# A change to a kernel

A Trainium2 kernel in raw Bass. Each change is traced through the code before it is run; then its result is given, and at the end why.

## The inputs

From the reference program:

~~~python
D_MODEL = 1024
BATCH = 1
SEQ = 512
DEPTH = 1
HEAD_DIM = 64
N_ATTN_HEADS = 8
ATTN_WIDTH = N_ATTN_HEADS * HEAD_DIM
N_SGU_GROUPS = 8
SGU_GROUP_DIM = 64
SGU_WIDTH = N_SGU_GROUPS * SGU_GROUP_DIM
MIX_WIDTH = ATTN_WIDTH + SGU_WIDTH
IN_WIDTH = 3 * ATTN_WIDTH + 2 * SGU_WIDTH
DILATION_PATTERNS = ((128, 1), (512, 4), (2048, 16))
SGU_CHUNK = 128
ROPE_THETA = 500000.0
ROT_DIM = HEAD_DIM // 4
N_GROUPS = 4
EXPERTS_PER_GROUP = 8
TOP_K = 2
EXPERT_FF = 256
LN_EPS = 1e-5
NEG_INF = -1e30
DEEPNORM_ALPHA = (2 * DEPTH) ** 0.25
DEEPNORM_BETA = (8 * DEPTH) ** -0.25
DEPTH_2 = 2
GRID_W = 64
CTX_LEN = 256
N_EVEN = (DEPTH_2 + 1) // 2
N_ODD = DEPTH_2 // 2
EPS = 1e-6
ROPE_BASE = 10000.0
CHUNK = 128
Q_BLOCK = 128
RET_HEADS = 8
RET_DK = 64
RET_DV = 64
RET_WIDTH = RET_HEADS * RET_DV
SSD_HEADS = 8
SSD_HEADDIM = 64
SSD_INNER = SSD_HEADS * SSD_HEADDIM
SSD_GROUPS = 2
SSD_STATE = 128
SSD_CONV = 5
CONV_CH = SSD_INNER + 2 * SSD_GROUPS * SSD_STATE
MLA_HEADS = 16
def setup_inputs(seed=0):
    out = dict(first_inputs(seed))
    for name, value in second_inputs(seed + 1).items():
        if name != "x":
            out[name + "_2"] = value
    return out
def setup_inputs(seed=0):
    import zlib
    import numpy as np
    out = dict(_drawn_inputs(seed))
    spreads = {}
    factors = {'sgu_ln_b': 7.937,
     'b_group': 8.0,
     'b_expert': 8.0,
     'ssd_conv_b_2': 6.224,
     'ssd_d_2': 8.0,
     'ssd_norm_w_2': 8.0,
     'ret_gn_w_2': 8.0,
     'mla_q_norm_w_2': 8.0,
     'mla_kv_norm_w_2': 8.0,
     'final_norm_w_2': 2.79}
    for name, (base, spread) in spreads.items():
        noise = np.random.default_rng([zlib.crc32(name.encode()), seed]).standard_normal(out[name].shape)
        drawn = base * np.exp(spread * noise) if base else spread * noise
        out[name] = jnp.asarray(drawn.astype(out[name].dtype))
    for name, factor in factors.items():
        out[name] = (out[name] * factor).astype(out[name].dtype)
    return out
~~~

## The kernel

This version passes the check below. Parts that the changes do not touch are left out, as marked.

~~~python
import numpy as np
import concourse.bass as bass
from concourse import mybir
P = 128
F32 = mybir.dt.float32
F32R = mybir.dt.float32r
I32 = mybir.dt.int32
U32 = mybir.dt.uint32
NTILE = 24
ALU = mybir.AluOpType
ACT = mybir.ActivationFunctionType
AX = mybir.AxisListType.X
# ... lines 13 to 19 left out
def constants():
# ... lines 21 to 43 left out
    c = ((d >= 0) & (d <= 128)).astype(int) + ((d >= 0) & (d % 4 == 0)) + ((d >= 0) & (d % 16 == 0))
    lnc = np.array([-1e30, 0.0, np.log(2.0), np.log(3.0)], np.float32)[c]
# ... lines 46 to 58 stand in the diff
    xb_copy=("h1_T_copy", 8), cq_copy=("z_copy", 12), cqb_copy=("cq_copy", 4), ck_copy=("g_silu", 12), kp_copy=("conv_silu", 8),
    k_nope=("conv_raw", 16), scaled=("cond", 1),
# ... lines 61 to 66 left out
    pT_dve=("masked", 32), k_rope=("conv", 8), h2=("h1", 4), result=("h2", 4), combined=("logit", 4), selected=("chosen", 1),
    token_ids=("selected", 1), conv_w=("wsp_m", 1), log_a=("conv_w", 1), cums_used=("log_a", 1), neg_cum=("cums_used", 1))
class Lane:
    def __init__(self, e, own):
        self.e, self.own, self.passed, self.raised, self.tally, self.last = e, own, {}, {}, {}, None
    def wait_ge(self, sig, value):
        if value > 0 and sig.base + value > self.passed.get(sig.sem.name, 0):
            self.e.wait_ge(sig.sem, sig.base + value)
            self.passed[sig.sem.name] = sig.base + value
    def settle(self):
        if self.last:
            self.wait_ge(*self.last)
    def up(self, ins, sig):
        sig = sig or self.own
        assert sig.before is None or self.raised[sig.before[0]] == sig.before[1]
        n = self.raised[sig.name] = self.raised.get(sig.name, 0) + 1
        self.last = (sig, n)
        return ins.then_inc(sig.sem, 1)
    def tt(self, dst, a, b, op, inc=None):
        return self.up(self.e.tensor_tensor(dst, a, b, op), inc)
# ... lines 87 to 90 left out
    def stt(self, dst, a, s, b, op0, op1, inc=None):
        return self.up(self.e.scalar_tensor_tensor(dst, a, s, b, op0, op1), inc)
    def red(self, dst, a, op, neg=False, inc=None):
        return self.up(self.e.tensor_reduce(dst, a, AX, op, negate=neg), inc)
    def recip(self, dst, a, inc=None):
        return self.up(self.e.reciprocal(dst, a), inc)
    def copy(self, dst, src, inc=None):
        return self.up(self.e.tensor_copy(dst, src), inc)
    def fn(self, dst, src, f, inc=None, **kw):
        return self.up(self.e.activation(dst, src, f, **kw), inc)
    def cast(self, dst, src, inc=None):
        return self.up(self.e.copy(dst, src), inc)
    def mul(self, dst, src, by, inc=None):
        return self.up(self.e.mul(dst, src, by), inc)
    def acc(self, out, pairs, inc=None):
        for k, (l, r) in enumerate(pairs):
            ins = self.e.matmul(out, l, r, start=k == 0, stop=k == len(pairs) - 1)
        if inc:
            self.up(ins, inc)
    def each(self, outs, inc=None):
        for o, l, r in outs:
            ins = self.e.matmul(o, l, r, start=True, stop=True)
        if inc:
            self.up(ins, inc)
    def turns(self, pairs, ident, inc):
        for o, i_ in pairs:
            ins = self.e.transpose(o, i_, ident[0:i_.shape[0], 0:i_.shape[0]])
        self.up(ins, inc)
class Chain:
    def __init__(self, lane):
        self.lane = lane
    def tt(self, *a, **k):
        self.lane.settle()
        return self.lane.tt(*a, **k)
# ... lines 125 to 130 left out
    def red(self, *a, **k):
        self.lane.settle()
        return self.lane.red(*a, **k)
# ... lines 134 to 136 left out
    def copy(self, *a, **k):
        self.lane.settle()
        return self.lane.copy(*a, **k)
# ... lines 140 to 143 left out
    def __init__(self, name, sem, base, before=None):
        self.name, self.sem, self.base, self.before = name, sem, base, before
# ... lines 146 to 166 left out
def program(nc, A, out):
    S = Sems(nc, FOLLOWS)
# ... lines 169 to 171 left out
    PS = nc.alloc_psum_tensor("PS", [P, 4096], F32)
    def bk(i, n=512, at_=0):
        return PS[:, 512 * i + at_:512 * i + at_ + n]
    H, H_r = at("H", 0, 6144), at("Hr", 0, 6144, F32R)
    con, ada = at("con", 6144, 1436), at("ada", 7584, 192)
    gate, sm = at("gate", 7792, 2048), at("sm", 9840, 292)
# ... lines 178 to 180 left out
    MIX, MIXr = at("MIX", E0 + 6144, 6144), at("MIXr", E0 + 6144, 6144, F32R)
    R, X = at("R", E0 + 12288, 12288), at("X", E0 + 24576, 6144)
# ... lines 183 to 195 left out
    ident, ones, iot = C["ident"], C["ones"], C["iot"]
# ... lines 197 to 205 left out
    def piece(src, freed, hi=None):
        U.append(dict(src=src, k=src.shape[0] // P, n=src.shape[1], freed=freed, hi=hi, hi_free=None, ord=None))
# ... lines 208 to 230 left out
    W0 = A["ret_ssd_w_in_2"][0]
    WQK = len(U)
# ... lines 233 to 239 stand in the diff
        piece(W0[:, a:a + 256], done, hib[n % 2])
# ... lines 241 to 243 left out
    W1 = A["mla_w_in_2"][0]
    wuq, wukv = A["mla_w_uq_2"][0], A["mla_w_ukv_2"][0]
    def ffn_pieces(l):
# ... lines 247 to 258 left out
        for what, gs in st:
# ... lines 260 to 264 left out
            for g in gs:
                hi = wHP[l][(len(U) - FFN[l]) % 3]
                if what == "down":
                    piece(A["w_ffn_down_2"][l][256 * g:256 * g + 256, :], (S(f"down{l}"), n_dn), hi)
                else:
                    w = A["w_ffn_gate_2" if what == "gate" else "w_ffn_up_2"][l]
                    piece(w[:, 256 * g:256 * g + 256], (S(f"gu{l}"), n_gu), hi)
    ffn_pieces(0)
    MLA = len(U)
# ... lines 274 to 280 stand in the diff
        for b in range(3):
            piece(wuq[:, 768 * hf + 256 * b:768 * hf + 256 * b + 256], (S("uq"), 12 * hf + 12))
        piece(wukv[:, 1024 * hf:1024 * hf + 1024], (S("ukv"), 12 * hf + 12))
# ... lines 284 to 287 left out
    for n, u in enumerate(U):
        u["slot"], u["turn"] = n % 4, 16 * (n // 4 + 1)
# ... lines 290 to 298 left out
    def fetch(s, n, *after):
# ... lines 300 to 304 left out
        s.e.dma_start(cut(u, u["raw"]), u["src"].rearrange("(k p) n -> p k n", p=P)).then_inc(S(f"piece{u['slot']}").sem, 16)
    def landed(x, n):
        x.wait_ge(S(f"piece{U[n]['slot']}"), U[n]["turn"])
        return cut(U[n], U[n]["raw"])
# ... lines 309 to 327 left out
        a.fn(dst, src, f, inc=S("val"), **kw)
# ... lines 329 to 354 left out
        c.tt(x, x, b, ALU.add, inc=inc)
# ... lines 356 to 374 left out
    def ada_pe(p, c):
        if c < 24:
# ... lines 377 to 379 left out
            for i in range(2):
                for j in range(4):
                    k = 2 * j + i
                    ins = p.e.matmul(PS[32 * j:32 * j + 32, 512 * b:512 * b + 512], cTv[:, k, :], w[k // 4][:, k % 4, :], start=i == 0, stop=i == 1)
# ... lines 384 to 414 left out
    def begin_sp(s):
# ... lines 416 to 424 left out
        s.wait_ge(S("cond_T"), 1)
# ... lines 426 to 439 left out
    def begin_act(a):
        a.wait_ge(S("in"), 96)
        a.fn(cond, cond, ACT.Silu, inc=S("cond"))
        for k in range(8):
            a.wait_ge(S("x_T"), k + 1)
            a.cast(xH[:, k, :], bk((k + 1) % 8), inc=S("x_high"))
    def begin_dve(v):
        v.wait_ge(S("cond_T"), 1)
# ... lines 448 to 450 left out
        v.copy(bcol, bk(0, 96, 16), inc=S("bcol"))
# ... lines 452 to 477 left out
    qT = R[:, 0:2048].rearrange("p (k t) -> p k t", k=4)
    kT = R[:, 2048:4096].rearrange("p (k t) -> p k t", k=4)
    vt = R[:, 4096:6144].rearrange("p (t d) -> p t d", t=4)
    ut = R[:, 6144:8192].rearrange("p (t d) -> p t d", t=4)
# ... lines 482 to 490 left out
    def proj1_pe(p):
        p.wait_ge(S("x_low"), 8)
        def turn(i):
            p.wait_ge(S("roped1"), i + 1)
            p.wait_ge(S("qkT_copy"), i - 1)
            x = tmp[i % 2][:, 0:256]
            p.turns([(bk(6 + i % 2, 128, 128 * b), x[:, 128 * b:128 * b + 128]) for b in range(2)], ident, S("qk_T"))
# ... lines 498 to 522 left out
    def proj1_act(a):
        high(a, W_IN[0])
        for n in range(10):
# ... lines 526 to 530 left out
            for t in range(4):
# ... lines 532 to 536 left out
                a.wait_ge(S("proj1"), g + 1)
# ... lines 538 to 540 left out
                elif n < 8:
                    i = g - 16
                    a.wait_ge(S("qk_T"), i - 1)
# ... lines 544 to 552 left out
    def turned_act(a, i):
        a.wait_ge(S("qk_T"), i + 1)
# ... lines 555 to 557 left out
    def proj1_dve(v):
# ... lines 559 to 566 left out
        for n in range(10):
# ... lines 568 to 572 left out
            for t in range(4):
# ... lines 574 to 576 left out
                if n < 2:
                    v.wait_ge(S("proj1"), g + 1)
# ... lines 579 to 587 left out
            if n == 8:
                for h in range(2):
                    v.wait_ge(S("wsp_T"), h + 1)
                    v.copy(wspT[:, 4 * h:4 * h + 4, :], bk(6 + h).rearrange("p (g t) -> p g t", g=4), inc=S("wsp_copy"))
# ... lines 592 to 598 stand in the diff
    ADA_AT = range(6, 35, 8)
    def attn1_pe(p):
# ... lines 601 to 603 left out
        p.wait_ge(S("v_copy"), 8)
        p.wait_ge(S("ada_copy"), 16)
# ... lines 606 to 626 stand in the diff
                nk, x = units1[m][1] + 1, xb[m % 3]
                p.wait_ge(S("prob"), m + 1)
                p.wait_ge(S("prob_T_copy"), m - 1)
                p.turns([(bk(3 + m % 2, 128, 128 * b), x[:, 128 * b:128 * b + 128]) for b in range(nk)], ident, S("prob_T"))
# ... lines 631 to 633 left out
    def attn1_dve(v):
        c = 16
        for n in range(35):
            if n < 32:
# ... lines 638 to 640 left out
                v.wait_ge(S("score"), n + 1)
                v.wait_ge(S("prob_T"), n - 2)
# ... lines 643 to 646 left out
            if 1 <= n <= 32:
                w = 128 * units1[n - 1][1] + 128
                x, (m, l) = xb[(n - 1) % 3][:, 0:w], ml(n - 1)
                v.wait_ge(S("exp1"), n)
# ... lines 651 to 656 left out
    def attn1_act(a):
        a.wait_ge(S("gated"), 4)
        c = 16
        for n in range(35):
            if n < 32:
                w = 128 * units1[n][1] + 128
# ... lines 663 to 679 stand in the diff
                c += 1
    lnr = X[:, 1024:5120]
    wr = X[:, 0:288].rearrange("p (k n) -> p k n", k=8)
    br = X[:, 288:324]
    hT = MIX[:, 2048:6144].rearrange("p (k t) -> p k t", k=8)
    lg = X[:, 5120:5264].rearrange("p (t n) -> p t n", t=4)
    def out1_sp(s):
        s.wait_ge(S("masked"), 32)
# ... lines 688 to 692 left out
        for g in range(4):
            s.e.dma_start(wr[:, :, 4 + 8 * g:12 + 8 * g], A["w_expert"][0][g].rearrange("(k p) n -> p k n", p=P)).then_inc(S("in3").sem, 16)
# ... lines 695 to 701 stand in the diff
            p.turns([(bk(3 + k % 3, 128, 128 * t), mix1[:, t, 128 * k:128 * k + 128]) for t in range(4)], ident, S("mix_T"))
        p.wait_ge(S("mix_T_copy"), 4)
        def logits(t):
            p.wait_ge(S("h1"), t + 1)
            for b in range(2):
                p.wait_ge(S("h1_T_copy"), 2 * t + b - 1)
                p.turns([(bk(4 + b, 128, 128 * j), hl[:, t, 128 * (4 * b + j):128 * (4 * b + j) + 128]) for j in range(4)],
                        ident, S("h1_T"))
# ... lines 710 to 737 left out
    def out1_dve(v):
        def logit(t):
            v.wait_ge(S("logit_m"), t + 1)
# ... lines 741 to 781 left out
        p.acc(bk(1, 48), sel, inc=S("row_ids"))
# ... lines 783 to 789 left out
    def route_dve(v):
# ... lines 791 to 808 left out
        es, e1, o1, o2, kk8, e2 = (rt0[:, 96 + 32 * j:128 + 32 * j] for j in range(6))
# ... lines 810 to 825 left out
        c.tt(dd, m2, m1, ALU.subtract, inc=S("arg"))
# ... lines 827 to 831 left out
        v.wait_ge(S("logit_m"), 4)
        c.tt(v4d(A1), ohb, v8(o1).unsqueeze(2).to_broadcast([P, 4, 4, 8]), ALU.mult)
        c.tt(v4d(A2), ohb, v8(o2).unsqueeze(2).to_broadcast([P, 4, 4, 8]), ALU.mult)
        c.tt(AS, A1, A2, ALU.add, inc=S("chosen"))
# ... lines 836 to 891 left out
        v.ts(idx, bk(1, 48), 4096.0, None, ALU.add, inc=S("token_ids"))
# ... lines 893 to 899 stand in the diff
    sil, ab, abT = ([MIX[:, a_ + 256 * j:a_ + 256 * j + 256] for j in range(2)] for a_ in (0, 512, 1024))
    aT = AT[:, :].rearrange("p (k t) -> p k t", k=8)
    hgT = [aT[:, :, 128 * j:128 * j + 128] for j in range(2)]
    hnb0 = [aT[:, :, 256 + 128 * j:384 + 128 * j] for j in range(2)]
    hnb6 = [MIX[:, 2688:3712], MIX[:, 1152:2176]]
    TILES = [x for i in range(8) for x in (2 * i, 2 * i + 1, MORE_AT + i)]
    at_tile = {n: j for j, n in enumerate(TILES)}
    def expert_slot(n, r):
        return XSLOT[6 * (n % 2) + r if n < MORE_AT else 12 + r % 2][0]
    def more_ready(n, third_):
        return S("w_more"), 32 * (3 * (n - MORE_AT) + third_ + 1)
    def expert_piece(s, n, r):
        half = r // 2
        if n < 2:
            s.wait_ge(*XSLOT[6 * n + r][1])
        elif r < 4:
            s.wait_ge(S("up"), at_tile[n - 2] + 1)
# ... lines 917 to 922 left out
    def more_pieces(s, n, third_):
        if third_ == 1:
            s.wait_ge(S("up_half"), n - MORE_AT + 1)
        elif third_ == 2:
            s.wait_ge(S("up"), at_tile[n] + 1)
        elif n > MORE_AT:
            s.wait_ge(S("down"), 2 * at_tile[n - 1] + 2)
        else:
            s.wait_ge(*XSLOT[12][1])
# ... lines 932 to 958 left out
    def experts_pool(g):
# ... lines 960 to 965 left out
        for j in range(NTILE + 5):
            if j < NTILE:
                n = TILES[j]
                g.wait_ge(S("rows_T"), 2 * (j - 2))
# ... lines 970 to 980 left out
    def experts_pe(p):
# ... lines 982 to 988 left out
        def up(j, ks):
            n = TILES[j]
            for k in ks:
                for e in range(2):
                    w = expert_slot(n, 2 * (k // 4) + e).rearrange("p (k n) -> p k n", k=4)
                    ins = p.e.matmul(PS[64 * e:64 * e + 64, 512 * (2 + j % 2):512 * (3 + j % 2)],
                                     hgT[j % 2][:, k, 64 * e:64 * e + 64], w[:, k % 4, :], start=k == 0, stop=k == 7)
            p.up(ins, S("up" if ks[-1] == 7 else "up_half"))
        def down(j):
# ... lines 998 to 1001 left out
            for c in range(2):
                p.wait_ge(S(f"y_copy{c}"), j)
                for f in range(2):
                    for e in range(2):
                        ins = p.e.matmul(PS[64 * e:64 * e + 64, 512 * (5 + c):512 * (6 + c)],
# ... lines 1007 to 1035 left out
    def experts_act(a):
# ... lines 1037 to 1040 left out
        def rows(j):
            a.wait_ge(S("rows_T"), 2 * j + 1)
            a.wait_ge(S("up"), j - 1)
            a.cast(hgT[j % 2][:, 0:4, :], bk(0).rearrange("p (k t) -> p k t", k=4), inc=S("rowsA"))
        rows(0)
        for j in range(NTILE + 1):
            if j < NTILE:
                a.wait_ge(S("up"), j + 1)
# ... lines 1049 to 1063 left out
    def experts_dve(v):
        def rows(j):
            v.wait_ge(S("rows_T"), 2 * j + 2)
            v.wait_ge(S("up"), j - 1)
# ... lines 1068 to 1154 left out
    def qkv_pe(p):
        def project(i):
            w, t = G6[i]
            p.wait_ge(S("proj6_copy"), i - 3)
            p.wait_ge(S("tail_act"), 4 * TAIL_OF[t])
            p.wait_ge(S("tail_dve"), 4 * TAIL_OF[t])
            if w == "v":
                p.wait_ge(S("w_v"), 32)
                ws = [w_v[k // 4][:, k % 4, :] for k in range(8)]
            else:
                w0 = WQK + (2 if w == "k" else 0)
                pair = [landed(p, w0), landed(p, w0 + 1)]
                ws = [pair[k // 4][:, k % 4, :] for k in range(8)]
            p.acc(bk(i % 4), [(aT[:, k, 128 * t:128 * t + 128], ws[k]) for k in range(8)], inc=S("proj6"))
        def turn(i):
            m, x = T6.index(i), src6(i)
            p.wait_ge(*((S("roped6"), R6.index(i) + 1) if i in R6 else (S("proj6_copy"), i + 1)))
            p.wait_ge(S("qk6_copy"), m - 1)
            p.turns([(bk(4 + m % 2, 128, 128 * b), x[:, 128 * b:128 * b + 128]) for b in range(4)], ident, S("qk6_T"))
# ... lines 1174 to 1181 left out
        project(3)
        turn(2)
        project(4)
        tail(2)
        project(5)
        turn(3)
        tail(3)
        for i in range(6, 10):
# ... lines 1190 to 1210 stand in the diff
        def copy(i):
            w, t = G6[i]
            a.wait_ge(S("proj6"), i + 1)
            if i == 0:
                a.wait_ge(S("down"), 2 * NTILE)
                a.wait_ge(S("normed_T"), 4)
            if w == "q":
                m = [j for j in T6 if G6[j][0] == "q" and G6[j][1] % 2 == t % 2 and j < i]
                if m:
                    a.wait_ge(S("qk6_T"), T6.index(m[-1]) + 1)
                a.cast(qtmp[t % 2], bk(i % 4), inc=S("proj6_copy"))
            elif w == "k":
                a.mul(rk[:, t, :], bk(i % 4), 0.125, inc=S("proj6_copy"))
            else:
                if t < 4:
                    a.wait_ge(S("combined"), 4)
                a.cast(rv[:, t, :], bk(i % 4), inc=S("proj6_copy"))
        def turned(i):
# ... lines 1229 to 1231 left out
            a.wait_ge(S("qk6_T"), m + 1)
# ... lines 1233 to 1262 left out
        for i in range(10, 14):
            copy(i)
# ... lines 1265 to 1268 left out
        for i in range(14, 18):
# ... lines 1270 to 1276 stand in the diff
            v.wait_ge(S("scaled"), 4)
# ... lines 1278 to 1283 left out
            head_dve(v, t, hnb6[t % 2])
# ... lines 1285 to 1299 stand in the diff
    gnw, snw = X[:, 3072:3584], X[:, 3584:4096]
    def qkv_sp(s):
        for n in range(2):
            fetch(s, WQK + n, (S("down"), 2 * at_tile[15] + 2))
        for b in range(2):
            s.e.dma_start(w_v[b], W0[512 * b:512 * b + 512, 1024:1536].rearrange("(k p) n -> p k n", p=P)).then_inc(S("w_v").sem, 16)
        for n in range(2, 4):
            fetch(s, WQK + n, (S("down"), 2 * NTILE))
    def qkv_pool(g):
        for t in range(4):
            if t == 0:
# ... lines 1311 to 1316 stand in the diff
        g.wait_ge(S("h2"), 4)
        for dst, src in ((dl, row(A["ret_decay_logit_2"][0].rearrange("a h -> (a h)"), 16)),
                         (dtb, row(A["ssd_dt_bias_2"][0].rearrange("a h -> (a h)"), 16)),
                         (alog, row(A["ssd_a_log_2"][0].rearrange("a h -> (a h)"), 16)),
                         (dsk, row(A["ssd_d_2"][0], 8)), (cw[0:5, :], A["ssd_conv_w_2"][0]),
# ... lines 1322 to 1327 stand in the diff
    td = X[:, 2048:2176]
# ... lines 1329 to 1333 left out
        c.tt(u, x, u, ALU.min, inc=S("arg"))
        ask(v)
        c.ts(w, u, 1.0, None, ALU.add, inc=S("arg"))
# ... lines 1337 to 1346 left out
    def softplus_act(a, u, w, lw):
        answer(a, u, u, ACT.Exp)
        answer(a, lw, w, ACT.Ln)
    def decay_dve(v):
        v.wait_ge(S("params"), 128)
# ... lines 1352 to 1358 left out
        c.tt(WW, ET, CU, ALU.subtract, inc=S("arg"))
        ask(v)
        c.ts(sA, la, -1.0, None, ALU.mult)
        v.wait_ge(S("proj6"), 10)
        for h in range(8):
# ... lines 1364 to 1375 stand in the diff
        a.wait_ge(S("arg"), n + 1)
        a.fn(WW, WW, ACT.Exp)
# ... lines 1378 to 1384 stand in the diff
    Eb = X[:, 1024:2048].rearrange("p (h i) -> p h i", h=8)
# ... lines 1386 to 1481 left out
    def ret_pe(p):
# ... lines 1483 to 1490 left out
        p.wait_ge(S("proj6_copy"), 18)
        scan_pe(p, "_r", 0, rval, lambda t: [(128 * q, 128, rqT[:, q, 128 * t:128 * t + 128]) for q in range(4)],
                lambda t: [(128 * q, 128, rk[:, t, 128 * q:128 * q + 128]) for q in range(4)], prep, lambda i: None)
    def ret_act(a):
        def side(i):
            if i == 0:
                high(a, RET)
# ... lines 1498 to 1504 stand in the diff
        a.wait_ge(S("conv_w"), 1)
        scan_act(a, "_r", 0, lambda i: None, side)
    def ret_dve(v):
        def mixed(i):
            wv = Wb[i % 2].rearrange("p (h i) -> p h i", h=8)
            pair = lambda a_, j: a_.rearrange("p (g j) i -> p g j i", j=2)[:, :, j, :]
# ... lines 1511 to 1522 left out
        v.wait_ge(S("proj6_copy"), 18)
        v.wait_ge(S("qk6_T"), 12)
# ... lines 1525 to 1529 left out
    def gnorm_pe(p):
        p.wait_ge(S("a_low"), 8)
        p.wait_ge(S("conv_w"), 1)
# ... lines 1533 to 1537 left out
    def gnorm_act(a):
        answer(a, v48, v48, ACT.Sqrt)
        for n in range(2):
            high(a, RET + n + 1)
            for t in range(6):
                a.wait_ge(S("gproj"), 6 * n + t + 1)
                if n == 0 and t == 0:
                    a.wait_ge(S("kv_r"), 10)
                a.fn(sg[:, t, 256 * n:256 * n + 256], bk(4 + (6 * n + t) % 4, 256), ACT.Silu, inc=S("g_silu"))
    def gnorm_dve(v):
        v.wait_ge(S("kv_r"), 10)
# ... lines 1549 to 1585 left out
    def conv_pe(p):
# ... lines 1587 to 1589 left out
        p.wait_ge(S("y_copy_r"), 6)
        def turn(b):
            p.wait_ge(S("conv_silu"), b + 1)
            for j, (t0, nt) in enumerate(((0, 4), (4, 2))):
                p.wait_ge(S("xb_copy"), 2 * (b - 1) + j + 1)
                p.turns([(bk(4 + j, 128, 128 * q), CSRC(b)[:, 128 * (t0 + q):128 * (t0 + q) + 128]) for q in range(nt)],
                        ident, S("xb_T"))
# ... lines 1597 to 1610 left out
    def conv_act(a):
        a.wait_ge(S("params"), 128)
        a.fn(ea, alog, ACT.Exp, inc=S("exp_a"))
# ... lines 1614 to 1751 left out
    def ssd_pool(g):
# ... lines 1753 to 1762 left out
        g.wait_ge(S("kv_s"), 10)
# ... lines 1764 to 1790 left out
    def mix_pe(p):
        p.wait_ge(S("gated_r"), 6)
        p.wait_ge(S("y_copy_s"), 6)
# ... lines 1794 to 1796 left out
        def turn(k, j):
            t0, nt = ((0, 4), (4, 2))[j]
            i = 2 * k + j
            p.wait_ge(S("mixed_T_copy"), i - 3)
            p.turns([(bk(i % 4, 128, 128 * q), mx[:, t0 + q, 128 * k:128 * k + 128]) for q in range(nt)], ident, S("mixed_T"))
# ... lines 1802 to 1809 left out
    def mix_act(a):
        def turned(k, j):
            t0, nt = ((0, 4), (4, 2))[j]
# ... lines 1813 to 1859 left out
    def ffn_pe(p, l, oT_, first_w, end):
# ... lines 1861 to 1875 left out
        for m_, (what, gs, first) in enumerate(STEPS[l]):
            if m_ == 2:
                gates_pe(p, l, 5, l == 0, TMPS[l], (7,))
            if what != "down":
                g = gs[0]
                wh, wl = parts(p, first)
                for f in range(2):
                    fs = slice(128 * f, 128 * f + 128)
                    for j, (t0, ln) in enumerate(segs):
# ... lines 1885 to 1891 left out
                        if m_ == 0:
                            p.wait_ge(S(f"a_low{l}"), (t0 + ln) // 128)
# ... lines 1894 to 2036 left out
    hn1 = [R[:, 1024 * j:1024 * j + 1024] for j in range(3)]
    aT1 = AT1[:, :].rearrange("p (k t) -> p k t", k=8)
# ... lines 2039 to 2044 stand in the diff
    ckT = X[:, 3072:4608].rearrange("p (k t) -> p k t", k=2)
# ... lines 2046 to 2072 left out
    def query_act(a, t):
        if t < 4:
            a.wait_ge(S("cq_a"), t + 1)
# ... lines 2076 to 2083 left out
    def latent_pe(p):
# ... lines 2085 to 2090 left out
        def turn_q(t):
            for h, (k0, m) in enumerate(((0, 4), (4, 2))):
                p.wait_ge(S("cq_norm"), t + 1)
                p.wait_ge(S("cqT_copy"), 2 * (t - 1) + h + 1)
                p.turns([(bk(h, 128, 128 * j), cq[:, t, 128 * (k0 + j):128 * (k0 + j) + 128]) for j in range(m)], ident, S("cq_T"))
        def turn_k(i):
            t = CK[i]
            p.wait_ge(S("ck_norm"), i + 1)
            p.wait_ge(S("ckT_copy"), i - 1)
            p.turns([(bk(5 + i % 2, 128, 128 * j), ck[:, t, 128 * j:128 * j + 128]) for j in range(2)], ident, S("ck_T"))
        p.wait_ge(S("tail_dve"), 72)
        p.wait_ge(S("tail_act"), 72)
        for t in range(4):
            p.wait_ge(S("cq_copy"), 4)
            p.wait_ge(S("cqb_copy"), t - 1)
            p.acc(bk(2 + t % 2, 256), [(aT1[:, k, 128 * t:128 * t + 128], w[:, k, :]) for k in range(8)], inc=S("cq_b"))
            if t:
                turn_q(t - 1)
        w = landed(p, MLA + 3)
        for i, t in enumerate(CK):
            p.wait_ge(*((S("ck_copy"), i - 1) if i > 1 else (S("cqb_copy"), i + 3)))
            p.acc(bk(2 + i % 2, 256), [(aT1[:, k, 128 * t:128 * t + 128], w[:, k, :]) for k in range(8)], inc=S("ckv"))
            if i == 0:
                turn_q(3)
# ... lines 2115 to 2125 stand in the diff
        def head(x, n, r):
            a.settle()
            a.fn(junk[:, 0:n], x, ACT.Square, inc=S("square"), accum_out=r)
            answer(a, r, r, ACT.Sqrt)
        a.wait_ge(S("down0"), 72)
        for t in range(4):
            a.wait_ge(S("cq_b"), t + 1)
            a.cast(cq[:, t, 512:768], bk(2 + t % 2, 256), inc=S("cqb_copy"))
            head(cq[:, t, :], 768, rr2[:, t:t + 1])
        for i, t in enumerate(CK):
# ... lines 2136 to 2144 stand in the diff
        v.wait_ge(S("norm_w_T"), 1)
        v.copy(nw[:, 0:6], bk(4, 6))
        v.copy(nw[:, 6:8], bk(4, 2, 8))
# ... lines 2148 to 2171 left out
        for i, t in enumerate(CK):
            head(ck[:, t, :], 256, rr2[:, 4 + t:5 + t], S("ck_norm"))
            if i == 0:
                turned_q(3)
            else:
# ... lines 2177 to 2183 stand in the diff
        g.wait_ge(S("ac_low0"), 11)
        g.e.dma_start(nrm[0:6, 0:128], A["mla_q_norm_w_2"][0].rearrange("(k p) -> k p", p=P)).then_inc(S("norm_w").sem, 16)
# ... lines 2186 to 2189 left out
    qTm = R[0:96, 0:4096].rearrange("p (h t) -> p h t", h=8)
    kTm = R[0:96, 4096:10240].rearrange("p (h t) -> p h t", h=8)
    vm = AT1[:, 0:3072].rearrange("p (t d) -> p t d", t=6)
    qx = [R[:, 10240:11008], R[:, 11008:11776]]
    pb = [AT1[:, 3072:3840], AT1[:, 3840:4608], R[:, 10240:11008]]
    pTm = [Z[:, 4608:6144].rearrange("p (b q) -> p b q", b=3) for Z in (AT1, X)]
    oT = MIX1[:, 0:4096].rearrange("p (k t) -> p k t", k=8)
    SC = 96.0 ** -0.5
    units2 = [(h, t) for h in range(8) for t in range(4)]
    QK2 = [("q", t) for t in range(4)] + [("k", t) for t in range(6)]
# ... lines 2200 to 2209 stand in the diff
        def turn(i):
            what, t = QK2[i]
            n = 20 * hf + 2 * i
            x = qx[t % 2]
            if what == "q":
                p.wait_ge(S("q_rope"), 4 * hf + t + 1)
            else:
                p.wait_ge(S("k_nope"), 12 * hf + 2 * t + 2)
                p.wait_ge(S("k_rope"), 6 * hf + t + 1)
            for b in range(2):
                p.wait_ge(S("qk2_act"), n // 2)
                p.wait_ge(S("qk2_dve"), n // 2)
                p.turns([(PS[0:96, 512 * (6 + b) + 128 * j:512 * (6 + b) + 128 * j + 128],
                          x[:, 96 * (4 * b + j):96 * (4 * b + j) + 96]) for j in range(4)], ident, S("qk2_T"))
# ... lines 2224 to 2243 left out
        for n in range(35):
            if n < 32:
                h, t = units2[n]
                q = 32 * hf + n
                p.wait_ge(S("exp2"), q - 1)
                b = 2 * (n % 2)
                p.each([(bk(b), qTm[:, h, 128 * t:128 * t + 128], kTm[:, h, 0:512]),
# ... lines 2251 to 2262 stand in the diff
                p.wait_ge(S("prob2"), q + 1)
                for g in range(2):
                    p.wait_ge(S("pT_act" if g == 0 else "pT_dve"), q)
                    p.turns([(bk(4 + g, 128, 128 * b), x[:, 384 * g + 128 * b:384 * g + 128 * b + 128]) for b in range(3)], ident, S("p2_T"))
    def heads_act(a, hf):
        def turned(i):
# ... lines 2269 to 2271 left out
            a.wait_ge(S("qk2_T"), n + 1)
            a.cast(dT[:, 0:4, 128 * t:128 * t + 128], PS[0:96, 512 * 6:512 * 7].rearrange("p (h t) -> p h t", h=4), inc=S("qk2_act"))
        a.wait_ge(S("p2_T"), 64 * hf)
        for t in range(4):
            a.wait_ge(S("qk2_T"), 20 * hf + 2 * (t - 1) if t > 1 else 0)
# ... lines 2277 to 2282 left out
        for t in range(6):
            xk = qx[t % 2].rearrange("p (h d) -> p h d", h=8)
            a.wait_ge(S("qk2_T"), 20 * hf + 2 * (3 + t - 1))
# ... lines 2286 to 2291 left out
        for n in range(35):
            if n < 32:
# ... lines 2294 to 2297 left out
                a.wait_ge(S("p2_T"), 2 * (q - 2))
                a.fn(x, PS[:, 512 * b:512 * b + 768], ACT.Exp, inc=S("exp2"), bias=m, accum_out=l)
            if n >= 3 and units2[n - 3][1] == 3:
# ... lines 2301 to 2307 stand in the diff
                a.wait_ge(S("p2_T"), 2 * q + 1)
                a.wait_ge(S("o2"), 8 * hf + units2[n - 2][0])
                a.cast(pTm[0][:, :, 128 * t:128 * t + 128], bk(4, 384).rearrange("p (b q) -> p b q", b=3), inc=S("pT_act"))
    def heads_dve(v, hf):
        def turned(i):
# ... lines 2313 to 2315 left out
            v.wait_ge(S("qk2_T"), n + 2)
            v.copy(dT[:, 4:8, 128 * t:128 * t + 128], PS[0:96, 512 * 7:512 * 8].rearrange("p (h t) -> p h t", h=4), inc=S("qk2_dve"))
        for t in range(4):
            v.wait_ge(S("uq_copy"), 12 * hf + 3 * t + 3)
# ... lines 2320 to 2326 stand in the diff
                g = 2 * t + b
                v.wait_ge(S("k_nope"), 12 * hf + g + 1)
                v.copy(vm[:, t, 256 * b:256 * b + 256].rearrange("p (h d) -> p h d", h=4),
                       bk(3 + g % 3).rearrange("p (h d) -> p h d", h=4)[:, :, 64:128], inc=S("v_take"))
            v.settle()
            v.copy(xk[:, :, 64:96], kp[:, t, :].unsqueeze(1).to_broadcast([P, 8, 32]), inc=S("k_rope"))
            turned(3 + t)
        turned(9)
        for n in range(35):
            if n < 32:
                q = 32 * hf + n
                b = 2 * (n % 2)
                v.wait_ge(S("score2"), q + 1)
                v.wait_ge(S("exp2"), q - 7)
                v.red(ml(n)[0], PS[:, 512 * b:512 * b + 768], ALU.max, neg=True, inc=S("top2"))
            if 1 <= n <= 32:
                q = 32 * hf + n - 1
                x, (m, l) = pb[(n - 1) % 3], ml(n - 1)
                v.wait_ge(S("exp2"), q + 1)
# ... lines 2346 to 2348 left out
            if 2 <= n < 34:
                q = 32 * hf + n - 2
                t = units2[n - 2][1]
                v.wait_ge(S("p2_T"), 2 * q + 2)
                v.wait_ge(S("o2"), 8 * hf + units2[n - 2][0])
# ... lines 2354 to 2372 left out
    def tensor(e):
# ... lines 2374 to 2387 left out
        ffn_pe(p, 0, aT, RWO, next_pe)
# ... lines 2389 to 2395 stand in the diff
        a = Lane(e, S("own_act"))
# ... lines 2397 to 2495 left out
~~~

## The check

Each version is built for the chip and then run in the instruction-level simulator with its race detector on. The run must end, and the outputs must be finite and agree with the reference within bounds. A version can fail by a data race, a semaphore race, a deadlock, NaN or inf, wrong values, a read of memory that it has not written, or a refusal by the build. The simulator fills memory that was never written with NaN and refuses most reads of bytes that still belong to an earlier tile.

## Change 1, to the kernel above

~~~diff
--- before.py
+++ after.py
@@ -46,13 +46,13 @@
     lnc = lnc.reshape(4, P, S_).transpose(1, 0, 2).reshape(P, 4 * S_)
     return np.ascontiguousarray(pack), np.ascontiguousarray(lnc)
 FOLLOWS = dict(
-    score2=("score", 32), o2=("o", 8), p2_T=("prob_T", 32), qk6_T=("qk_T", 16), qk2_T=("qk6_T", 12), kv_s=("kv_r", 10),
+    score2=("score", 32), o2=("o", 4), p2_T=("prob_T", 32), qk6_T=("qk_T", 16), qk2_T=("qk6_T", 12), kv_s=("kv_r", 10),
     y_s=("y_r", 6), inter_s=("inter_r", 10), sc_s=("raw_r", 12), outp0=("out1", 8), outp1=("outp0", 12), gu0=("up", 24),
     gu1=("gu0", 88), down0=("down", 48), down1=("down0", 72), mixed_T=("mix_T", 4), conv_in=("gproj", 12), zproj=("conv_in", 16),
     uq=("cq_b", 4), ukv=("ckv", 6), xb_T=("h1_T", 8), cq_T=("xb_T", 12), ck_T=("wsp_T", 3), gate_m05=("gate_m02", 4),
     gate_m12=("gate_m05", 4), gate_m15=("gate_m12", 2), cum_s=("spatial", 4), row_ids=("ranks", 1), cums=("row_ids", 1),
-    conv_w_T=("cond_T", 1), norm_w_T=("conv_w_T", 1), cq_a=("dt_raw", 6), kpe=("logit_m", 4), rows_T=("x_T", 8), proj6=("proj1", 40),
-    y_copy_s=("y_copy_r", 6), exp2=("exp1", 32), o2_copy=("o_copy", 8), pT_act=("prob_T_copy", 32), gate05=("gate02", 4),
+    conv_w_T=("cond_T", 1), norm_w_T=("conv_w_T", 1), cq_a=("dt_raw", 2), kpe=("logit_m", 4), rows_T=("x_T", 8), proj6=("proj1", 40),
+    y_copy_s=("y_copy_r", 6), exp2=("exp1", 32), o2_copy=("o_copy", 4), pT_act=("prob_T_copy", 32), gate05=("gate02", 4),
     gate12=("gate05", 4), gate15=("gate12", 2), a_high=("x_high", 8), a_high0=("a_high", 8), a_high1=("a_high0", 6),
     gu_silu0=("silu", 24), gu_silu1=("gu_silu0", 44), ac_high0=("rowsA", 24), ac_high1=("ac_high0", 11), qk6_copy=("qkT_copy", 16),
     qk2_act=("qk6_copy", 12), proj6_copy=("act1", 32), uq_copy=("proj6_copy", 18), mixed_T_copy=("mix_T_copy", 4),
@@ -233,7 +233,7 @@
     pieces512(W0[:, 0:512], lambda c: (S("proj6"), 14))
     pieces512(W0[:, 512:1024], lambda c: (S("proj6"), 18))
     DT = len(U)
-    piece(W0[:, 3584:3600], (S("dt_raw"), 6))
+    piece(W0[:, 3584:3600], (S("dt_w"), 1))
     RET = len(U)
     for n, a in enumerate((1536, 1792, *range(2560, 3584, 256), 2048, 2304)):
         done = (S("gproj"), 6 * n + 6) if n < 2 else (S("conv_in"), 4 * n - 4) if n < 6 else (S("zproj"), 6 * n - 30)
@@ -274,7 +274,7 @@
     pieces512(W1[:, 0:512], lambda c: (S("cq_a"), 4))
     piece(W1[:, 512:768], (S("cq_b"), 4))
     piece(W1[:, 768:1024], (S("ckv"), 6))
-    piece(W1[:, 1024:1056], (S("kpe"), 6))
+    piece(W1[:, 1024:1056], (S("kpe"), 2))
     UQ = []
     for hf in range(2):
         UQ.append(len(U))
@@ -592,7 +592,8 @@
                 v.wait_ge(S("wsp_T"), 3)
                 v.copy(bsp, bk(6, 8), inc=S("wsp_copy"))
         gated(3)
-    units1 = [(h, t) for h in range(8) for t in range(4)]
+    units1 = [(2 * hp + e, t) for hp in range(4) for t in range(4) for e in range(2)]
+    probT = [ut, MIX[:, 2048:4096].rearrange("p (t d) -> p t d", t=4)]
     xb = tmp[0:3]
     mT = AT[:, 0:4096].rearrange("p (k t) -> p k t", k=8)
     ml = lambda n: (sm[:, 2 * (n % 8):2 * (n % 8) + 1], sm[:, 2 * (n % 8) + 1:2 * (n % 8) + 2])
@@ -606,21 +607,22 @@
         p.wait_ge(S("ada_add"), 15)
         c = 16
         for n in range(35):
-            if n < 32:
-                h, t = units1[n]
-                r0 = 64 * (h % 2)
-                p.wait_ge(S("masked"), n - 2)
-                p.each([(bk(n % 3, 128 * t + 128), qT[r0:r0 + 64, h // 2, 128 * t:128 * t + 128],
-                         kT[r0:r0 + 64, h // 2, 0:128 * t + 128])], inc=S("score"))
-            if n >= 3 and units1[n - 3][1] == 3:
-                h = units1[n - 3][0]
-                r0 = 64 * (h % 2)
+            if n < 32 and n % 2 == 0:
+                for m in (n, n + 1):
+                    h, t = units1[m]
+                    r0 = 64 * (h % 2)
+                    p.wait_ge(S("masked"), m - 2)
+                    p.each([(bk(m % 3, 128 * t + 128), qT[r0:r0 + 64, h // 2, 128 * t:128 * t + 128],
+                             kT[r0:r0 + 64, h // 2, 0:128 * t + 128])], inc=S("score"))
+            if n >= 3 and units1[n - 3][1] == 3 and units1[n - 3][0] % 2:
+                hp = units1[n - 3][0] // 2
                 p.wait_ge(S("prob_T_copy"), n - 2)
-                p.wait_ge(S("o_copy"), h)
-                po = PS[r0:r0 + 64, 512 * 5:512 * 6]
+                p.wait_ge(S("o_copy"), hp)
                 for b in range(4):
-                    ins = p.e.matmul(po[:, 128 * b:512], vt[:, b, 64 * h:64 * h + 64], ut[:, b, 128 * b:512],
-                                     start=b == 0, stop=b == 3)
+                    for e in range(2):
+                        h = 2 * hp + e
+                        ins = p.e.matmul(PS[64 * e:64 * e + 64, 512 * 5 + 128 * b:512 * 6], vt[:, b, 64 * h:64 * h + 64],
+                                         probT[e][:, b, 128 * b:512], start=b == 0, stop=b == 3)
                 p.up(ins, S("o"))
             if 2 <= n < 34:
                 m = n - 2
@@ -663,17 +665,16 @@
                 x, (m, l) = xb[n % 3], ml(n)
                 a.wait_ge(S("top"), n + 1)
                 a.fn(x[:, 0:w], x[:, 0:w], ACT.Exp, inc=S("exp1"), bias=m, accum_out=l)
-            if n >= 3 and units1[n - 3][1] == 3:
-                h = units1[n - 3][0]
-                r0 = 64 * (h % 2)
-                a.wait_ge(S("o"), h + 1)
-                a.cast(mT[r0:r0 + 64, h // 2, :], PS[r0:r0 + 64, 512 * 5:512 * 6], inc=S("o_copy"))
+            if n >= 3 and units1[n - 3][1] == 3 and units1[n - 3][0] % 2:
+                hp = units1[n - 3][0] // 2
+                a.wait_ge(S("o"), hp + 1)
+                a.cast(mT[:, hp, :], bk(5), inc=S("o_copy"))
             if 2 <= n < 34:
                 m = n - 2
                 h, t = units1[m]
                 a.wait_ge(S("prob_T"), m + 1)
-                a.wait_ge(S("o"), h)
-                a.cast(ut[:, 0:t + 1, 128 * t:128 * t + 128], bk(3 + m % 2, 128 * t + 128).rearrange("p (b q) -> p b q", b=t + 1),
+                a.wait_ge(S("o"), h // 2)
+                a.cast(probT[h % 2][:, 0:t + 1, 128 * t:128 * t + 128], bk(3 + m % 2, 128 * t + 128).rearrange("p (b q) -> p b q", b=t + 1),
                        inc=S("prob_T_copy"))
             if n in ADA_AT:
                 ada_act(a, c)
@@ -695,7 +696,7 @@
         s.e.dma_start(br[:, 0:4], row(A["b_group"][0], 4)).then_inc(S("in3").sem, 16)
         s.e.dma_start(br[:, 4:36], row(A["b_expert"][0].rearrange("g e -> (g e)"), 32)).then_inc(S("in3").sem, 16)
     def out1_pe(p):
-        p.wait_ge(S("o_copy"), 8)
+        p.wait_ge(S("o_copy"), 4)
         p.wait_ge(S("prob_T_copy"), 32)
         for k in range(4):
             p.wait_ge(S("mix_T_copy"), k - 2)
@@ -893,7 +894,7 @@
     third = [gate[:, :], X[:, 1024:3072]]
     XSLOT = [(HIw[:, 0:2048], (S("proj1"), 40)), (HIw[:, 2048:4096], (S("proj1"), 40)), (gate[:, :], (S("ada_row"), 16)),
              (R[:, 8192:10240], (S("spatial"), 4))]
-    XSLOT += [(R[:, a_:a_ + 2048], (S("o"), 8)) for a_ in (0, 2048, 4096, 6144, 10240)]
+    XSLOT += [(R[:, a_:a_ + 2048], (S("o"), 4)) for a_ in (0, 2048, 4096, 6144, 10240)]
     XSLOT += [(X[:, 1024:3072], (S("h1"), 4))] + [(ring[:, a_:a_ + 2048], (S("ada_row"), 24)) for a_ in (4096, 6144, 0, 2048)]
     hg = [MIX[:, 4096:5120], MIX[:, 5120:6144], X[:, 0:1024]]
     yo = [MIX[:, 2048:3072], MIX[:, 3072:4096]]
@@ -1190,21 +1191,24 @@
             project(i)
             if i == 6:
                 turn(5)
-        for i in range(10, 14):
+        for i in range(10, 18):
             project(i)
             if i > 10:
                 turn(i - 1)
-        w = landed(p, DT)
-        p.wait_ge(S("proj6_copy"), 14)
-        for t in range(6):
-            p.acc(bk(6 + t % 2, 16, 16 * (t // 2)), [(aT[:, k, 128 * t:128 * t + 128], w[:, k, :]) for k in range(8)], inc=S("dt_raw"))
-        p.wait_ge(S("params"), 128)
-        p.turns([(bk(7, 6, 256 + 6 * b), cw[:, 128 * b:128 * b + 128]) for b in range(8)], ident, S("conv_w_T"))
-        turn(13)
-        for i in range(14, 18):
-            project(i)
-            if i > 14:
-                turn(i - 1)
+            if i == 14:
+                p.wait_ge(S("dt_w"), 1)
+                for b, (t0, ln) in ((6, (0, 512)), (7, (512, 256))):
+                    for r in range(2):
+                        for j in range(4):
+                            ins = p.e.matmul(PS[32 * j:32 * j + 32, 512 * b:512 * b + ln], dtw[:, 2 * j + r, :], aT[:, 2 * j + r, t0:t0 + ln],
+                                             start=r == 0, stop=r == 1)
+                    p.up(ins, S("dt_raw"))
+            if i == 15:
+                p.wait_ge(S("params"), 128)
+                p.wait_ge(S("dt_copy"), 2)
+                p.wait_ge(S("sel32"), 1)
+                p.each([(bk(6, 16, 16 * t), dts[:, 128 * t:128 * t + 128], sel32[:, 0:16]) for t in range(6)], S("dt_sel"))
+                p.turns([(bk(6, 6, 256 + 6 * b), cw[:, 128 * b:128 * b + 128]) for b in range(8)], ident, S("conv_w_T"))
         turn(17)
     TAIL_OF = {4: 1, 5: 2, 0: 3, 1: 4, 2: 5, 3: 6}
     def qkv_act(a):
@@ -1270,7 +1274,12 @@
             copy(i)
             if i > 14:
                 turned(i - 1)
+            if i == 15:
+                for b, (t0, ln) in ((6, (0, 512)), (7, (512, 256))):
+                    a.wait_ge(S("dt_raw"), b - 5)
+                    a.cast(dts[:, t0:t0 + ln], bk(b, ln), inc=S("dt_copy"))
         turned(17)
+        softplus_act(a, X[:, 5632:5728], X[:, 5728:5824], sm[:, 32:128])
     def qkv_dve(v):
         def one(t):
             ca, cb = cmb[2 * (t % 2):2 * (t % 2) + 2]
@@ -1285,15 +1294,20 @@
         for t in range(4):
             one(t)
             tail_dve(v, 6, aT[:, :, 128 * t:128 * t + 128], 0, 0, 1, t)
+        v.red(sel32, ident.rearrange("p (j n) -> p n j", n=32), ALU.add, inc=S("sel32"))
         for i in range(10, 14):
             roped(v, i)
         decay_dve(v)
         for i in range(14, 18):
             roped(v, i)
+        dt_dve(v)
     def roped(v, i):
         w, t = G6[i]
         v.wait_ge(S("proj6_copy"), i + 1)
         rope(v, src6(i), 8, 64, 0, 32, cR[:, t, :], sR[:, t, :], u5, v5, S("roped6"))
+    dtw = MIX[:, 3712:3968].rearrange("p (k n) -> p k n", k=8)
+    dts = X[:, 2176:2944]
+    sel32 = sm[:, 224:256]
     pr = X[:, 4096:4160]
     dl, dtb, alog, dsk = pr[:, 0:16], pr[:, 16:32], pr[:, 32:48], pr[:, 48:56]
     cw = MIX[0:6, 0:1024]
@@ -1311,6 +1325,7 @@
                 g.wait_ge(S("y_kept0"), 16 * 12)
                 g.wait_ge(S("y_kept1"), 16 * 12)
                 g.wait_ge(S("down"), 2 * NTILE)
+                g.up(g.e.memset(MIX[:, 3712:3968], 0.0), None)
             g.wait_ge(S("combined"), t - 1)
             for s_ in range(2):
                 g.e.dma_start(cmb[2 * (t % 2) + s_], yd[S_ * s_ + 128 * t:S_ * s_ + 128 * t + 128, :]).then_inc(S(f"gathered{t}").sem, 16)
@@ -1322,6 +1337,8 @@
                          (cw[5:6, :], A["ssd_conv_b_2"][0].rearrange("(a n) -> a n", a=1)),
                          (gnw, row(A["ret_gn_w_2"][0], 512)), (snw, row(A["ssd_norm_w_2"][0], 512))):
             g.e.dma_start(dst, src).then_inc(S("params").sem, 16)
+        g.settle()
+        g.copy(dtw[:, :, 0:16], landed(g, DT), inc=S("dt_w"))
     la, sA, sB = X[:, 4160:4176], X[:, 4176:4192], X[:, 4192:4208]
     CU, WW, ET = X[:, 4208:4224], X[:, 4224:4240], X[:, 4240:4256]
     Dr = X[:, 1024:2048].rearrange("p (h i) -> p h i", h=8)
@@ -1364,12 +1381,12 @@
             c.ts(td, C["dm"], la[:, h:h + 1], None, ALU.mult)
             c.stt(Dr[:, h, :], C["dm"], sA[:, 8 + h:9 + h], td, ALU.mult, ALU.min, inc=S("arg") if h == 7 else None)
         ask(v)
-        for t in range(6):
-            v.wait_ge(S("dt_raw"), t + 1)
-            v.tt(dt[:, t, :], bk(6 + t % 2, 16, 16 * (t // 2)), dtb, ALU.add, inc=S("dt_sum"))
+    def dt_dve(v):
+        v.wait_ge(S("dt_sel"), 1)
+        v.tt(dt, bk(6, 96).rearrange("p (t n) -> p t n", t=6), dtb.unsqueeze(1).to_broadcast([P, 6, 16]), ALU.add)
         softplus_dve(v, fl(dt), 96, X[:, 5632:5728], X[:, 5728:5824], sm[:, 32:128], sm[:, 128:224])
         v.wait_ge(S("conv_w_T"), 1)
-        v.copy(X[:, 4256:4304], bk(7, 48, 256), inc=S("conv_w"))
+        v.copy(X[:, 4256:4304], bk(6, 48, 256), inc=S("conv_w"))
     def decay_act(a):
         softplus_act(a, sA, sB, sm[:, 0:16])
         n = count(a, "val")
@@ -1378,7 +1395,6 @@
         a.fn(ET, ET, ACT.Exp)
         a.fn(CU, CU, ACT.Exp, inc=S("val"))
         answer(a, X[:, 1024:2048], X[:, 1024:2048], ACT.Exp)
-        softplus_act(a, X[:, 5632:5728], X[:, 5728:5824], sm[:, 32:128])
     mx = MIX[:, :].rearrange("p (t d) -> p t d", t=6)
     vh = lambda a: a.rearrange("p (h d) -> p h d", h=8)
     Wb = [X[:, 2048:3072], X[:, 0:1024]]
@@ -1498,7 +1514,7 @@
             elif i <= 8:
                 if i == 1:
                     a.wait_ge(S("h2_kept"), 64)
-                    a.wait_ge(S("dt_raw"), 6)
+                    a.wait_ge(S("dt_raw"), 2)
                     a.wait_ge(S("proj6"), 18)
                 a.cast(aH[:, i - 1, :], aT[:, i - 1, :], inc=S("a_high"))
         a.wait_ge(S("params"), 128)
@@ -2039,6 +2055,7 @@
     cq = R[:, 3072:6144].rearrange("p (t d) -> p t d", t=4)
     nrm = MIX1[:, 4800:6144]
     nw, rr2, junk = nrm[:, 256:264], nrm[:, 264:284], nrm[:, 284:1052]
+    kps = junk
     ck = MIX1[:, 3072:4608].rearrange("p (t d) -> p t d", t=6)
     kp = MIX1[:, 4608:4800].rearrange("p (t d) -> p t d", t=6)
     cqT = X[:, 0:3072].rearrange("p (k t) -> p k t", k=6)
@@ -2115,11 +2132,17 @@
             else:
                 turn_k(i - 1)
         w = landed(p, MLA + 4)
-        for t in range(6):
-            p.wait_ge(*((S("kp_copy"), t - 1) if t > 1 else (S("ck_copy"), t + 5)))
-            p.acc(bk(2 + t % 2, 32), [(aT1[:, k, 128 * t:128 * t + 128], w[:, k, :]) for k in range(8)], inc=S("kpe"))
-            if t == 0:
-                turn_k(5)
+        p.wait_ge(S("ck_copy"), 6)
+        for b, (t0, ln) in ((2, (0, 512)), (3, (512, 256))):
+            for r in range(2):
+                for j in range(4):
+                    ins = p.e.matmul(PS[32 * j:32 * j + 32, 512 * b:512 * b + ln], w[:, 2 * j + r, :], aT1[:, 2 * j + r, t0:t0 + ln],
+                                     start=r == 0, stop=r == 1)
+            p.up(ins, S("kpe"))
+        turn_k(5)
+        p.wait_ge(S("kp_raw"), 2)
+        p.wait_ge(S("cqT_copy"), 8)
+        p.each([(bk(4, 32, 32 * t), kps[:, 128 * t:128 * t + 128], sel32) for t in range(6)], S("kp_sel"))
     CK = [4, 5, 0, 1, 2, 3]
     def latent_act(a):
         tail_act(a, 1, aT1[:, :, 640:768], 1, 0, 1, 5)
@@ -2136,9 +2159,12 @@
             a.wait_ge(S("ckv"), i + 1)
             a.cast(ck[:, t, :], bk(2 + i % 2, 256), inc=S("ck_copy"))
             head(ck[:, t, :], 256, rr2[:, 4 + t:5 + t])
-        for t in range(6):
-            a.wait_ge(S("kpe"), t + 1)
-            a.cast(kp[:, t, :], bk(2 + t % 2, 32), inc=S("kp_copy"))
+        for b, (t0, ln) in ((2, (0, 512)), (3, (512, 256))):
+            a.wait_ge(S("kpe"), b - 1)
+            a.settle()
+            a.cast(kps[:, t0:t0 + ln], bk(b, ln), inc=S("kp_raw"))
+        a.wait_ge(S("kp_sel"), 1)
+        a.cast(kp, bk(4, 192).rearrange("p (t d) -> p t d", t=6), inc=S("kp_copy"))
         gates_act(a, 1, 2, False, (7,))
     def latent_dve(v):
         tail_dve(v, 0, aT1[:, :, 640:768], 1, 0, 1, 5)
@@ -2177,7 +2203,7 @@
                 turned_k(i - 1)
         turned_k(5)
         for t in range(4):
-            v.wait_ge(S("kp_copy"), t + 1)
+            v.wait_ge(S("kp_copy"), 1)
             rope(v, kp[:, t, :], 1, 32, 0, 16, cM[:, t, :], sM[:, t, :], uM, vM, S("kp_rope"))
     def latent_pool(g):
         g.wait_ge(S("down0"), 72)
@@ -2200,10 +2226,10 @@
     def heads_pe(p, hf):
         if hf == 0:
             gates_pe(p, 1, 2, False, GS1, (7,))
-            p.wait_ge(S("kp_copy"), 6)
+            p.wait_ge(S("kp_copy"), 1)
             p.wait_ge(S("cqT_copy"), 8)
         p.wait_ge(S("ckT_copy"), 6)
-        p.wait_ge(S("o2_copy"), 8 * hf)
+        p.wait_ge(S("o2_copy"), 16 * hf)
         p.wait_ge(S("exp2"), 32 * hf)
         p.wait_ge(S("pT_act"), 32 * hf)
         p.wait_ge(S("pT_dve"), 32 * hf)
@@ -2251,12 +2277,14 @@
                         (bk(b + 1, 256), qTm[:, h, 128 * t:128 * t + 128], kTm[:, h, 512:768])], inc=S("score2"))
             if n >= 3 and units2[n - 3][1] == 3:
                 h = units2[n - 3][0]
-                r0 = 64 * (h % 2)
                 p.wait_ge(S("pT_act"), 32 * hf + n - 2)
                 p.wait_ge(S("pT_dve"), 32 * hf + n - 2)
-                p.wait_ge(S("o2_copy"), 8 * hf + h)
-                p.acc(PS[r0:r0 + 64, 512 * 6:512 * 7], [(vm[:, b, 64 * h:64 * h + 64], pTm[b // 3][:, b % 3, :]) for b in range(6)],
-                      inc=S("o2"))
+                p.wait_ge(S("o2_copy"), 2 * (8 * hf + h))
+                for b in range(6):
+                    for e in range(2):
+                        ins = p.e.matmul(PS[64 * e:64 * e + 64, 512 * 6:512 * 6 + 256], vm[:, b, 64 * h:64 * h + 64],
+                                         pTm[b // 3][:, b % 3, 256 * e:256 * e + 256], start=b == 0, stop=b == 5)
+                p.up(ins, S("o2"))
             if 2 <= n < 34:
                 q = 32 * hf + n - 2
                 x = pb[(n - 2) % 3]
@@ -2301,7 +2329,8 @@
                 h = units2[n - 3][0]
                 r0, hh = 64 * (h % 2), 8 * hf + h
                 a.wait_ge(S("o2"), hh + 1)
-                a.cast(oT[r0:r0 + 64, hh // 2, :], PS[r0:r0 + 64, 512 * 6:512 * 7], inc=S("o2_copy"))
+                for e in range(2):
+                    a.cast(oT[r0:r0 + 64, hh // 2, 256 * e:256 * e + 256], PS[64 * e:64 * e + 64, 512 * 6:512 * 6 + 256], inc=S("o2_copy"))
             if 2 <= n < 34:
                 q = 32 * hf + n - 2
                 t = units2[n - 2][1]
@@ -2320,7 +2349,7 @@
             rope(v, qx[t % 2], 8, 96, 64, 16, cM[:, t, :], sM[:, t, :], uM, vM, S("q_rope"))
             if t:
                 turned(t - 1)
-        v.wait_ge(S("kp_copy"), 6)
+        v.wait_ge(S("kp_copy"), 1)
         for t in range(6):
             xk = qx[t % 2].rearrange("p (h d) -> p h d", h=8)
             for b in range(2):
@@ -2389,7 +2418,7 @@
         latent_pe(p)
         heads_pe(p, 0)
         heads_pe(p, 1)
-        p.wait_ge(S("o2_copy"), 16)
+        p.wait_ge(S("o2_copy"), 32)
         p.wait_ge(S("exp2"), 64)
         ffn_pe(p, 1, oT, MWO, nothing)
     def scalar(e):
~~~

### Trace

1. Hunks in order.
   - FOLLOWS: bases for `o2`, `o2_copy` and `cq_a`.
   - The DT piece is freed by `dt_w`, the rope-key piece by `kpe` 2.
   - `units1` is reordered; `probT` adds MIX[2048:4096].
   - attn1 PE and ACT: scores in pairs, one `o` per head pair in bank 5.
   - `XSLOT` and out1 counts.
   - qkv: `dtw`, `dts`, `sel32`, banks 6 and 7, `dt_raw` 2, `dt_copy`, `dt_sel`; the softplus moves.
   - Pool: memset and copy into `dtw`.
   - latent: `kps`, banks 2, 3 and 4, `kp_raw`, `kp_sel`, `kp_copy` 1.
   - heads: `o2` as two column halves, `o2_copy` doubled.

2. Bases. PE raises `o` where `units1[n - 3]` has t=3 and odd h: n = 10, 18, 26, 34, four times. ACT raises `o_copy` under the same test, four times. `dt_raw` is raised for b=6 and b=7, twice. The three constants match the assertion in `up`. The new names show no FOLLOWS entry; the rest of that dict is left out.

3. Scores in pairs: can m=n+1 deadlock? At n=0 the waits are on -2 and -1, so none. At n=10, m=10 waits `masked` 8 and m=11 waits `masked` 9, that is unit 8. DVE masks unit 8 after `score` 9, issued by PE at n=8, and `prob_T` 6, from the turn of unit 5 at n=7. Both precede PE's n=10. Bank 11%3=2 was last unit 8's, whose reading `masked` 9 closes. At n=30, m=31 waits 29 in the same manner. No cycle.

4. `probT` reuse. Units 0 to 7 belong to hp=0. At n=10 PE waits `prob_T_copy` 8 (ACT reached it at n=9), emits `o`, then turns unit 8. ACT at n=10 waits `o` 1, copies bank 5, then waits `a.wait_ge(S("o"), h // 2)` = 1 before unit 8's overwrite. The last pair at n=34 waits `prob_T_copy` 32 and `o_copy` 3. Columns read for b are 128b:512, exactly those written by t ≥ b; no unwritten byte is read. The two heads write quadrants 0-1 and 2-3 of bank 5, and the Trainium skill's PSUM page limits a start flag's clearing to the quadrants written, so the interleaved groups stand.

5. MIX[2048:4096]: can it hold live data? Shown later users include `hT`, `yo` and `hnb6`, all after attention in PE order or behind `y_kept`. An earlier occupant read by the projections would be ordered through PE before `prob_T`. ACT also waits `gated` 4. The layout of the gating stage is left out; no printed line puts another live buffer there.

6. `dtw`. Pool memsets MIX[3712:3968] after `y_kept0/1` 192 and `down` 48, so `yo` (3072:4096) is drained; `hnb6[0]` ends at 3712. Later `g.settle()` and the copy of the landed [P,8,16] piece raise `dt_w`. PE waits `dt_w` 1, so columns 16:32 are zeros and 0:16 weights. DT takes the slot of WQK, freed at `proj6` 14; PE needs it only after project(14). Pool's waits on `combined` and `h2` 4 belong to earlier DVE work. No cycle.

7. dt arithmetic. For j=0..3 and r=0,1, k=2j+r covers 0..7; quadrant j holds two k terms. `sel32` sums ident over j, giving 1 where p%32 = n. `dts` transposed times `sel32[:, 0:16]` sums the four quadrants for each token. All 768 `dts` columns are written (512 plus 256) before `dt_copy` 2. Values agree.

8. Progress at i=14 and 15. PE does turn(13), dt; project(15), turn(14), then waits `dt_copy` 2. ACT's copy(15) needs `proj6` 16 and turned(14) needs a turn already issued; then it casts both banks. turn(14) needs roped(14), after `decay_dve`, which no longer waits on dt. ACT answers that decay before copy(14); the dt softplus is now last on both engines, so `arg` and `val` keep their order.

9. Bank 6: DVE reads columns 0:96 after `dt_sel`, while PE transposes `cw` to 256:304. Is that a collision? roped(17) precedes `dt_dve` on DVE and waits `proj6_copy` 18, hence project(17), issued by PE after those transposes. The skill says matmuls complete in program order, so the read comes after them.

10. The moved block loses an order, though. Previously turn(17) came after DVE's dt and `conv_w` reads, through roped(17). Now PE can enter `ret_pe` with `dt_dve` still reading bank 6. `ret_pe` shows `proj6_copy` 18 and the bodies of `scan_pe` and `prep` are left out, so its banks are unseen. `gnorm_pe`, which fills banks 4 to 7, waits `conv_w` 1, and that closes the visible writer.

11. Other lifetimes. `dts` X[2176:2944] lies beyond `td` (2048:2176); `Wb[0]` overlaps it but is written by DVE after `dt_sel`, if DVE writes it as in `mixed`. `sel32` sm[224:256] lies past softplus's 128:224 and `ml`'s 0:16; other `sm` users are left out.

12. Rope key. kpe waits `ck_copy` 6 for banks 2 and 3. `kps` aliases `junk`; ACT's `a.settle()` waits the last Sqrt, which follows the Square through `answer`. Bank 4's earlier reader is DVE's `nw` copy, ahead of the `cqT_copy` 8 that PE awaits. `kp_copy` is raised once, and PE, rope and heads wait 1.

13. Heads. Each `o2` fills 256 columns of quadrants 0-1 and 2-3; ACT copies half e to oT[r0, 256e:], legal at partitions 0 and 64. For h=0, hf=1 the wait is 16, matching eight heads twice; the end is 32. `pT` still waits `o2` 8hf+h.

14. Weighing: no certain fault appears. The riskiest new access is DVE's late read of bank 6 against the following PE phase, closed in the printed lines by `conv_w` in `gnorm_pe` and, for the transposes, by `proj6_copy` 18. A pass is the likelier result, with a race from step 10's unseen banks as the main alternative.

Verdict before the run: it passes the check (chance of passing: 69 in 100).

### Result

The version passed the check. It also gave the right result on a Trainium2 chip.

## Why change 1 passed

A near version deadlocked:

~~~text
DeadlockException: Deadlock detected!
simulate(): machine quiescent with 48 timeline(s) still parked — deadlock:
  core 0 I-12591: parked on SemWait { wait: SyncWait { sync_type: semaphore, id: 100, ant_name: Some("s_proj1"), wait_mode: sem_ge_imm, wait_value: Some(57), wait_reg: None }, receive_overhead_ns: 8 }
  core 0 I-15538: parked on SemWait { wait: SyncWait { sync_type: semaphore, id: 128, ant_name: Some("s_act1"), wait_mode: sem_ge_imm, wait_value: Some(49), wait_reg: None }, receive_overhead_ns: 11 }
[cut]
~~~

From that version to this one:

~~~diff
--- before.py
+++ after.py
@@ -1295,4 +1295,5 @@
             one(t)
             tail_dve(v, 6, aT[:, :, 128 * t:128 * t + 128], 0, 0, 1, t)
+        v.red(sel32, ident.rearrange("p (j n) -> p n j", n=32), ALU.add, inc=S("sel32"))
         for i in range(10, 14):
             roped(v, i)
@@ -1300,5 +1301,4 @@
         for i in range(14, 18):
             roped(v, i)
-        v.red(sel32, ident.rearrange("p (j n) -> p n j", n=32), ALU.add, inc=S("sel32"))
         dt_dve(v)
     def roped(v, i):
~~~

The easiest place to break is the new `p.wait_ge(S("sel32"), 1)` in PE's `if i == 15:` block, which precedes `project(16)`. DVE must therefore issue the `sel32` reduction before any wait that needs `project(16)`. It does: `v.red(sel32, ...)` stands before `for i in range(10, 14):`, and it reads only the constant `ident`.

The near version had that line after the `range(14, 18)` loop. `roped(v, 16)` then waits for `proj6_copy` 17, which comes from ACT's `copy(16)`. That copy waits for `proj6` 17, raised by `project(16)`, which PE issues only after its `sel32` wait. The reduction sits behind `roped(v, 16)` on DVE, so the three engines form a cycle.

The printed counts fit. `proj6=("proj1", 40)` turns 17 into 57, as at I-12591, likely ACT's `copy(16)`. `proj6_copy=("act1", 32)` turns 17 into 49, as at I-15538, likely DVE's `roped`. PE's own `sel32` wait is not in the printed part of the message.

The deciding rule comes from the code: each lane issues in program order, so a signal must not be placed behind a wait that depends on it. The message reports a deadlock and prints two of the cycle's three waits.

The trace in hindsight. Step 8 decided progress, but it went from PE's `dt_copy` 2 straight on and never tested the `sel32` wait beside it. Step 7 proved the sums of `sel32`, not when DVE issues it. The pass was therefore forecast without closing the tightest wait, and step 14 named bank 6 as the riskiest access instead.

Steps 5, 10 and 11 left doubts on unprinted code: the gating layout, the banks of `scan_pe` and `prep`, and other users of `sm`. Step 8's place for ACT's decay answer and step 12's ordering through `answer` also rest on left-out lines. The simulator pass found no race, deadlock or wrong value from them, and the chip run, reported separately, gave the right result.

To carry over. When a change adds a wait on one engine between numbered stages, find where the signalling engine issues that signal, and check that no earlier wait on that engine needs a stage behind the new wait.
